# A change to a kernel

A Trainium2 kernel in Tile. Each change is traced through the code before it is run; then its result is given, and at the end why.

## The inputs

From the reference program:

~~~python
D_MODEL = 1024
BATCH = 1
SEQ = 512
DEPTH = 2
CHUNK = 64
Q_BLOCK = 128
N_EVEN = (DEPTH + 1) // 2
N_ODD = DEPTH // 2
DN_ALPHA = (2.0 * DEPTH) ** 0.25
DN_BETA = (8.0 * DEPTH) ** -0.25
LN_EPS = 1e-5
RMS_EPS = 1e-6
GLA_HEADS = 4
GLA_DK = 64
GLA_DV = 128
GLA_GATE_RANK = 16
GLA_TAU = 16.0
GLA_QK = GLA_HEADS * GLA_DK
GLA_V = GLA_HEADS * GLA_DV
GLA_SPLITS = (GLA_QK, GLA_QK, GLA_V, GLA_V, GLA_GATE_RANK)
GLA_IN = sum(GLA_SPLITS)
GLA_OFFSETS = tuple(int(o) for o in np.cumsum(GLA_SPLITS)[:-1])
RW_HEADS = 8
RW_N = 64
RW_W = RW_HEADS * RW_N
RW_DECAY_RANK = 64
RW_A_RANK = 64
RW_GATE_RANK = 160
RW_GN_EPS = 64e-5
RW_SPLITS = (RW_W, RW_W, RW_W, RW_DECAY_RANK, RW_A_RANK, RW_GATE_RANK)
RW_IN = sum(RW_SPLITS)
RW_OFFSETS = tuple(int(o) for o in np.cumsum(RW_SPLITS)[:-1])
EVEN_IN = GLA_IN + RW_IN
EVEN_MIX = GLA_V + RW_W
MLA_HEADS = 16
MLA_NOPE = 64
MLA_ROPE = 32
MLA_V = 64
MLA_Q_RANK = 768
MLA_KV_RANK = 256
MLA_MIX = MLA_HEADS * MLA_V
~~~

The reference program's inputs, by name, type and shape:

~~~text
x: float32 [1, 512, 1024]
positions: int32 [1, 512]
even_w_in: float32 [1, 1024, 3376]
gla_gate_w2: float32 [1, 16, 256]
gla_gate_b: float32 [1, 256]
gla_norm_g: float32 [1, 128]
rwkv_mu: float32 [1, 1824]
rwkv_w0: float32 [1, 512]
rwkv_w2: float32 [1, 64, 512]
rwkv_a0: float32 [1, 512]
rwkv_a2: float32 [1, 64, 512]
rwkv_g2: float32 [1, 160, 512]
rwkv_k_k: float32 [1, 512]
rwkv_k_a: float32 [1, 512]
rwkv_r_k: float32 [1, 8, 64]
rwkv_ln_g: float32 [1, 512]
rwkv_ln_b: float32 [1, 512]
even_w_out: float32 [1, 1024, 1024]
mla_w_in: float32 [1, 1024, 1056]
mla_q_norm_g: float32 [1, 768]
mla_w_q_b: float32 [1, 768, 1536]
mla_kv_norm_g: float32 [1, 256]
mla_w_kv_b: float32 [1, 256, 2048]
mla_w_out: float32 [1, 1024, 1024]
ffn_w_gate_up: float32 [2, 1024, 5632]
ffn_w_down: float32 [2, 2816, 1024]
ln_g: float32 [2, 2, 1024]
ln_b: float32 [2, 2, 1024]
~~~

## The kernel

This version passes the check below. Parts that the changes do not touch are left out, as marked.

~~~python
import math
import numpy as np
import concourse.bass as bass
import concourse.tile as tile
from concourse import mybir
F32 = mybir.dt.float32
F32R = mybir.dt.float32r
I32 = mybir.dt.int32
U32 = mybir.dt.uint32
AF = mybir.ActivationFunctionType
ALU = mybir.AluOpType
AX = mybir.AxisListType
PSUM = bass.MemoryType.PSUM
P = 128
S = 512
D = 1024
NK = D // P
CH = 64
# ... lines 19 to 28 left out
WID = [512, 512, 512, 512, 384, 384]
GROUPS = [(sum(WID[:j]), n) for j, n in enumerate(WID)]
class Cols:
    def __init__(self):
        self.off, self.parts, self.n = {}, [], 0
    def add(self, name, a):
        a = np.asarray(a)
        if a.ndim == 1:
            a = a.reshape(-1, P).T
        assert a.shape[0] == P, (name, a.shape)
        self.off[name] = (self.n, a.shape[1])
        self.parts.append(a)
        self.n += a.shape[1]
    def array(self):
        return np.ascontiguousarray(np.concatenate(self.parts, axis=1).astype(np.float32, copy=False))
def make_consts():
    c = Cols()
    p = np.arange(P)
    c.add("ident", np.eye(P))
# ... lines 48 to 66 left out
    tiles = [list(range(wl, wl + 64)) + list(range(al, al + 64)),
             list(range(gl, gl + 128)),
             list(range(gl + 128, gl + 160)) + list(range(glr, glr + 16))]
# ... lines 70 to 80 left out
def wblocks(w, tiles, width):
    K = w.shape[0]
    out = np.zeros((len(tiles), P, K // P, width), w.dtype)
    for i, cols in enumerate(tiles):
# ... lines 85 to 89 left out
def layout(inp):
    g = {k: np.asarray(v) for k, v in inp.items()}
    A = {}
    x = g["x"][0]
    A["x"] = np.ascontiguousarray(x)
    A["xT"] = np.ascontiguousarray(x.T)
    A["pos"] = np.ascontiguousarray(g["positions"])
    we = g["even_w_in"][0]
    A["w_even"] = wblocks(we, even_cols(), P)
    A["w_eo"] = kblocks(g["even_w_out"][0])
    A["w_mo"] = kblocks(g["mla_w_out"][0])
    rng = lambda a, n=P: list(range(a, a + n))
    for i in range(2):
        gu = g["ffn_w_gate_up"][i]
        for j, (c, n) in enumerate(GROUPS):
            b = np.stack([gu[:, c:c + n], gu[:, HID + c:HID + c + n]], axis=1)
            A[f"w_gu{i}{j}"] = np.ascontiguousarray(b.reshape(NK, P, 2 * n))
        A[f"w_dn{i}"] = kblocks(g["ffn_w_down"][i])
    wi = g["mla_w_in"][0]
    A["w_mi"] = wblocks(wi, [rng(QR), rng(QR + P)] + [rng(P * j) for j in range(6)], P)
    A["w_kpe"] = wblocks(wi, [rng(QR + KVR, 32)], 32)
# ... lines 111 to 113 left out
    A["w_q"] = wblocks(wq, nope + pe, P)
# ... lines 115 to 117 left out
    A["w_k"] = wblocks(wkv, [kn[256 * r:256 * r + 256] for r in range(4)], 256)
    A["w_v"] = np.ascontiguousarray(wkv[:, vv].reshape(2, P, 1024))
    t = np.arange(S)[None, :] // CH - 2 * np.arange(4)[:, None]
    A["bar"] = np.stack([(t == 0) * 1.0, (t == 1) * -1e30]).astype(np.float32)
    A["lng"] = np.ascontiguousarray(g["ln_g"].reshape(4, D))
    A["lnb"] = np.ascontiguousarray(g["ln_b"].reshape(4, D))
# ... lines 124 to 129 left out
    A["w_sm"] = sm
# ... lines 131 to 142 left out
    v.add("lnp", np.full((P, 1), 8 * math.log(2.0), np.float32))
# ... lines 144 to 147 left out
    A["vecs"] = v
    return A
class Ctx:
    @classmethod
    def of(cls, **k):
        c = cls()
        c.__dict__.update(k)
        return c
def gemm3(nc, out, wh, wl, xh, xl, first, last):
    nc.tensor.matmul(out, lhsT=wh, rhs=xh, start=first, stop=False)
    nc.tensor.matmul(out, lhsT=wh, rhs=xl, start=False, stop=False)
    nc.tensor.matmul(out, lhsT=wl, rhs=xh, start=False, stop=last)
def split(nc, h, l, src, eng=None):
    c = nc.scalar.copy(h, src)
    (eng or nc.vector).tensor_tensor(l, in0=src, in1=h, op=ALU.subtract)
    return c
def load_w(g, src, n, pool=None, eng=None):
# ... lines 165 to 167 left out
    nc.sync.dma_start(w[:, :n], src)
    h = pool.tile([P, 1024], F32R, tag="wh", name="wh", bufs=2)
    l = pool.tile([P, 1024], F32R, tag="wl", name="wl", bufs=2)
    split(nc, h[:, :n], l[:, :n], w[:, :n], eng)
    return h, l
def half_w(g, src, tag=None):
    nc = g.nc
    w = g.tp.tile([P, 512], F32, tag="w", name="w", bufs=3)
    h, l = (g.T(tag, n, dt=F32R) if tag else g.tp.tile([P, 512], F32R, tag=n, name=n, bufs=3) for n in ("wh", "wl"))
    nc.sync.dma_start(w, src)
    nc.scalar.copy(h, w)
    nc.gpsimd.tensor_tensor(l, in0=w, in1=h, op=ALU.subtract)
# ... lines 180 to 182 left out
def even_mixer(g, xh, xl, big, big2):
    nc = g.nc
    C, V = g.C, g.V
    tp = g.tp
    def T(tag, name, shape=(P, S), dt=F32):
        n = int(np.prod(shape[1:]))
        t = tp.tile([P, S], dt, tag=tag, name=name, bufs=g.slots[tag])[:, :n]
        if len(shape) == 3:
            t = t.rearrange("p (a b) -> p a b", b=shape[2])
        elif len(shape) == 4:
            t = t.rearrange("p (a b c) -> p a b c", b=shape[2], c=shape[3])
        return t
    def small(tag, shape, bufs=2):
        return tp.tile(list(shape), F32, tag=tag, name=tag, bufs=bufs)
    def ps(tag, n=""):
        return g.pp.tile([P, S], F32, tag=tag, name=f"ps_{tag[0]}{n}", bufs=g.banks[tag])
    g.T, g.small, g.ps = T, small, ps
    g.cb = ['c0', 'c1', 'c2', 'c2']
    def proj(i):
        ws = [half_w(g, g.I["w_even"][i][:, 512 * q:512 * q + 512]) for q in range(2)]
        o = ps("g")
        for k in range(NK):
            h, l = ws[k // 4]
            ks = slice(k % 4 * P, k % 4 * P + P)
            gemm3(nc, o, h[:, ks], l[:, ks], xh[:, k], xl[:, k], k == 0, k == NK - 1)
# ... lines 208 to 213 left out
    g.acc = [big[:, 3072:3584], big[:, 3584:4096]]
# ... lines 215 to 217 left out
    def load_x(k):
        t = T("S0", "xt")
        nc.sync.dma_start(t, g.I["xT"][k * P:(k + 1) * P, :])
        split(nc, xh[:, k], xl[:, k], t)
    def load_first(j, half):
        w, h, l = T("L", "fw"), T("S1", "fwh", dt=F32R), T("S2", "fwl", dt=F32R)
        nc.sync.dma_start(w, g.I["w_even"][j][:, half * 512:half * 512 + 512])
        split(nc, h, l, w)
        fw[j, half] = h, l
    first = [ps("g"), ps("g"), ps("c0")]
    for half in range(2):
# ... lines 229 to 232 left out
        for k in range(4 * half, 4 * half + 4):
            for j in range(3):
                h, l = fw[j, half]
                ks = slice(k % 4 * P, k % 4 * P + P)
                gemm3(nc, first[j], h[:, ks], l[:, ks], xh[:, k], xl[:, k], k == 0, k == NK - 1)
    g.load_consts()
    nc.sync.dma_start(wsm, g.I["w_sm"])
# ... lines 240 to 245 left out
    shift(first[0], *mu("mu_wa"), wa)
    nc.scalar.activation(wa[:64], wa[:64], AF.Tanh)
    g.sg = big2[:, 0, :S]
    shift(first[1], *mu("mu_g"), g.sg)
    nc.scalar.activation(g.sg, g.sg, AF.Sigmoid)
    o = first[2]
    g.sg2 = big2[:, 0, S:]
    nc.scalar.copy(g.sg2[32:48], o[32:48])
# ... lines 254 to 273 left out
    st = [Ctx() for i in range(4)]
    g.slow = 2.5
    def rproj(i):
        e = st[i]
        e.sw, e.av = sw[i], av[i]
        e.kT, e.rT, e.vT = T(f"S{i % 3}", "kT"), T(f"S{i % 3}", "rT"), T("E", "vT")
        for j, (t, n) in enumerate(((e.kT, "mu_k"), (e.rT, "mu_r"), (e.vT, "mu_v"))):
# ... lines 281 to 288 left out
    def gemms():
        yield 0
        for o in "0 1 2 k 3 v g".split():
# ... lines 292 to 320 left out
    def w_out():
        while not {"proj", "o0", "o1"} <= done:
            yield 1
        w = g.I["w_eo"]
        acc = [ps(t) for t in ("g", "g", "c1", "c1")]
        def part(t, k, wt, first, last):
            ts_ = slice(t * P, t * P + P)
            gemm3(nc, acc[t], xh[:, k, ts_], xl[:, k, ts_], *wt, k == first, k == last)
        def half(n, kb, tag=None):
            return [half_w(g, w[n, kb][:, 512 * q:512 * q + 512], tag) for q in range(2)]
        for kb in (2, 3, 0, 1):
            ws = half(0, kb)
            for q in range(2):
                k = 2 * kb + q
                while (f"o{k - 4}" if k > 3 else "oa") not in done:
                    yield 1
                split(nc, xh[:, k], xl[:, k], st[k - 4].out if k > 3 else g.oa[k])
# ... lines 338 to 341 left out
        nc.scalar.dma_start(x, g.I["x"].rearrange("(t p) d -> p t d", p=P))
        bs = g.cp.tile([P, 4, 2, 6], F32, tag="bs", name="bs", bufs=2)
        for t in range(4):
            residual(nc, x[:, t], acc[t], bs[:, t], 0)
        acc = [ps(t) for t in ("c0", "c0", "c2", "l")]
        norm = Norm(g, 0, x, bs)
        ws = {2 * kb + q: w for kb in (2, 3, 0, 1) for q, w in enumerate(half(1, kb, "S1" if kb > 1 else "S2"))}
        for t in range(4):
            for k in (4, 5, 6, 7, 0, 1, 2, 3):
                part(t, k, ws[k], 4, 3)
            residual(nc, x[:, t], acc[t], bs[:, t], 1)
            norm.scale(t)
            if t < 2:
                norm.turn(t, "g")
# ... lines 356 to 362 left out
def behind(g, ins, first):
    g.tc.add_manual_dep(ins.ins, first.ins.name, mybir.DependencyInfo(mybir.DependencyClass.NoSync, mybir.DependencyReason.DATA),
# ... lines 365 to 370 left out
    at = [0.0] * len(streams)
    mult = [1, 0.9, 0.7, 0.8, 1.5, 0.7, 1.6, 1]
    live = set(range(len(streams)))
# ... lines 374 to 388 left out
def rwkv_prep(g, e, i):
    nc = g.nc
    C, V, T, ps = g.C, g.V, g.T, g.ps
# ... lines 392 to 395 left out
    nc.vector.tensor_tensor(Wm, in0=cs, in1=e.sw, op=ALU.subtract)
# ... lines 397 to 406 left out
    nc.tensor.matmul(pss, lhsT=C("ones64"), rhs=sq, start=True, stop=True)
# ... lines 408 to 412 left out
    e.AR = AR = g.tp.tile([P, 2, S], F32, tag="AR", name="AR", bufs=2)
# ... lines 414 to 425 left out
    def tr(src):
        o = ps(g.cb[i], i)
        for j in range(4):
            nc.tensor.transpose(out=o[:, j * P:(j + 1) * P], in_=src[:, j * P:(j + 1) * P], identity=C("ident"))
        return o
    M = {}
    for src, n in ((Bt, "b"), (Kt, "k")):
        ma, mr = T(f"S{i % 3}", "Ma" + n, (P, 8, CH)), T(f"S{i % 3}", "Mr" + n, (P, 8, CH))
        def masked(h, ov):
            nc.vector.tensor_tensor(ma[:, 4 * h:4 * h + 4], in0=ov[:, :, 0], in1=bc(C("mS")[:, :CH].unsqueeze(1), [P, 4, CH]), op=ALU.mult)
            nc.vector.tensor_tensor(mr[:, 4 * h:4 * h + 4], in0=ov[:, :, 1], in1=bc(C("mS")[:, CH:].unsqueeze(1), [P, 4, CH]), op=ALU.mult)
        o = {}
        for hh in halves(g, i):
            o.update((h, ps(g.cb[i], i)) for h in hh)
            for c in range(NCH):
                for h in hh:
                    hs, cs_ = slice(64 * h, 64 * h + 64), slice(64 * (c % 2), 64 * (c % 2) + 64)
                    nc.tensor.matmul(o[h][cs_, (c // 2) * P:(c // 2 + 1) * P], lhsT=src[hs, c * CH:(c + 1) * CH],
# ... lines 444 to 447 left out
        if n == "b":
            tm = ss.rearrange("p (u t) -> p u t", t=CH)
            nc.vector.tensor_tensor(tm, in0=ma, in1=bc(C("m16").unsqueeze(1), [P, 8, CH]), op=ALU.mult)
# ... lines 451 to 462 left out
    nc.vector.tensor_tensor(e.Vt.rearrange("p (u v) -> p u v", v=CH), in0=ov, in1=bc(mn.unsqueeze(2), [P, 8, CH]), op=ALU.subtract)
    nc.scalar.copy(e.Btt, tr(Bt))
    nc.scalar.copy(e.Ktt, tr(Kt))
# ... lines 466 to 469 left out
    nc.tensor.matmul(pb, lhsT=C("ones64"), rhs=bq, start=True, stop=True)
# ... lines 471 to 480 left out
    for h in range(2):
        nc.scalar.copy(e.AM[h][:, :, 1, :], o.rearrange("p (h j v) -> p h j v", h=2, v=CH)[:, h])
    yield 2
def halves(g, i):
    return ((0, 1),) if g.banks[g.cb[i]] > 1 else ((0,), (1,))
# ... lines 486 to 489 left out
def bounce_in(g, src, dst):
    nc = g.nc
    d = g.dp.tile([8, 16, 8, 16], F32, tag="di", name="di", bufs=2)
    nc.sync.dma_start(d.rearrange("q r u t -> (q r) (u t)"), src.rearrange("p u t -> p (u t)"))
    for q in range(8):
        nc.sync.dma_start(dst[8 * q:8 * q + 8], d[q].transpose([1, 0, 2]))
def bounce_out(g, src, dst):
    nc = g.nc
    d = g.dp.tile([8, 8, 16, 16], F32, tag="do", name="do", bufs=4)
    nc.sync.dma_start(d.rearrange("q u r t -> (q u) (r t)"), src.rearrange("p r t -> p (r t)"))
    for q in range(8):
        nc.sync.dma_start(dst[16 * q:16 * q + 16], d[q].transpose([1, 0, 2]))
def rwkv_chunks(g, e, i):
    nc = g.nc
    C, T, ps, small, M = g.C, g.T, g.ps, g.small, e.M
# ... lines 505 to 520 left out
    m16 = bc(C("m16").rearrange("p (b t) -> p b t", t=16).unsqueeze(1), [P, 8, 4, 16])
    for d, s in ((D, Dc), (Dt, Dct)):
        nc.vector.tensor_tensor(d.rearrange("p u (b t) -> p u b t", t=16), in0=bc(s.unsqueeze(2), [P, 8, 4, 16]), in1=m16, op=ALU.mult)
    def off(nm):
        nc.vector.tensor_tensor(No, in0=M["ab"], in1=bc(C(nm).unsqueeze(1), [P, 8, CH]), op=ALU.mult)
# ... lines 526 to 532 left out
    nc.scalar.copy(W, prod(No, D))
# ... lines 534 to 539 left out
    nc.scalar.copy(W, prod(No, D))
# ... lines 541 to 544 left out
    for h in range(2):
# ... lines 546 to 551 left out
        nc.scalar.copy(x.rearrange("p j a n -> p (j a n)"), o)
# ... lines 553 to 574 left out
    def state_finish(par, ov, sel):
        nc.vector.tensor_tensor(sel(GT), in0=ov[:, :, 0, :], in1=bc(C("eye64").unsqueeze(1), [P, 4, CH]), op=ALU.add)
# ... lines 577 to 582 left out
    def out_finish(par, ov, sel):
        nc.vector.tensor_tensor(sel(RR), in0=ov[:, :, 0, :],
                                in1=e.R.rearrange("p (j q n) -> p j q n", q=2, n=CH)[:, :, par, :], op=ALU.add)
        nc.scalar.copy(sel(e.Y), ov[:, :, 1, :])
# ... lines 587 to 606 left out
def rwkv_out(g, e, i):
    nc = g.nc
    C, V, T, ps = g.C, g.V, g.T, g.ps
# ... lines 610 to 613 left out
    nc.tensor.matmul(pv, lhsT=C("ones64"), rhs=sq, start=True, stop=True)
# ... lines 615 to 635 left out
def gla_begin(g, pz):
    nc = g.nc
    V, T = g.V, g.T
    L = [Ctx(), Ctx()]
    for i, e in enumerate(L):
# ... lines 641 to 645 left out
        nc.vector.scalar_tensor_tensor(z, in0=z, scalar=0.0, in1=m, op0=ALU.min, op1=ALU.subtract)
# ... lines 647 to 651 left out
def gla_projections(g, L, proj, done):
    nc = g.nc
    T = g.T
    g.v, g.gate = [], []
    def keys():
        for i, e in enumerate(L):
# ... lines 658 to 660 left out
            nc.scalar.copy(e.k, proj(16 + 2 * i))
            yield 5 * g.slow
        done.add("gk")
    def plain(dst, c, name):
        for i in range(4):
            t = T("L" if name == "gv" else "S1", name)
            nc.scalar.copy(t, proj(c + i))
# ... lines 668 to 671 left out
def gla_scores(g, L):
    nc = g.nc
    C, T, ps = g.C, g.T, g.ps
    acc = [a.rearrange("p (c t) -> p c t", t=CH) for a in g.acc]
    for a in acc:
        nc.gpsimd.memset(a, 0.0)
    for n, m in enumerate((0, 32, 16, 8, 4, 2, 1)):
        msk = bc((C("eye64") if m == 0 else C(f"lv{m}")).unsqueeze(1), [P, NCH, CH]).bitcast(U32)
        for i, e in enumerate(L):
            if m == 0:
                ql, kl = e.q, e.k
            else:
# ... lines 684 to 688 left out
                nc.vector.tensor_tensor(dd[:, :, 1], in0=b3[:, :, 1], in1=ref, op=ALU.subtract)
                nc.vector.tensor_tensor(dd[:, :, 0], in0=ref, in1=b3[:, :, 0], op=ALU.subtract)
# ... lines 691 to 700 left out
            nc.vector.copy_predicated(cols(acc[i]), cols(msk), cols(o.rearrange("p (c t) -> p c t", t=CH)))
            yield 2.5
def gla_states(g, L):
    nc = g.nc
    C, T, ps = g.C, g.T, g.ps
# ... lines 706 to 708 left out
    def turn(h, o, i, one):
        if h:
            nc.tensor.transpose(out=o, in_=i, identity=one)
        else:
            nc.tensor.matmul(o, lhsT=i, rhs=one, start=True, stop=True)
    for i, e in enumerate(L):
        ke = T("v", "ke")
        nc.vector.tensor_tensor(ch(ke), in0=bc(ch(e.b)[:, :, CH - 1:CH], [P, NCH, CH]), in1=ch(e.b), op=ALU.subtract)
# ... lines 717 to 719 left out
        for c in range(NCH):
            for h in range(2):
                turn(h, p[hs[1 - h], c * CH:(c + 1) * CH], ke[hs[h], c * CH:(c + 1) * CH], C("ident")[hs[h], hs[h]])
        kt = T("v", "kt", (P, NCH, CH))
        nc.scalar.copy(kt.rearrange("p c t -> p (c t)"), p)
# ... lines 725 to 727 left out
        for r in range(2):
            p = ps("l")
            for j in range(4):
                for h in range(2):
                    turn(h, p[hs[1 - h], j * P:(j + 1) * P], g.v[2 * i + h][:, (4 * r + j) * CH:(4 * r + j + 1) * CH], C("ident"))
            for h in range(2):
                (nc.vector.tensor_copy if h else nc.scalar.copy)(SV[h][r][hs[1 - h]], p[hs[1 - h]].rearrange("p (c v) -> p c v", v=P))
            yield 3
        for r in range(2):
# ... lines 737 to 740 left out
            for c in range(4 * r, min(4 * r + 4, NCH - 1)):
                for h in range(2):
                    st, nx, kv = SV[h][r][hs[h], c % 4], SV[h][(c + 1) // 4][hs[h], (c + 1) % 4], o[hs[h], c % 4 * P:c % 4 * P + P]
                    if c == 0:
                        nc.gpsimd.memset(st, 0.0)
                        nc.scalar.copy(nx, kv)
# ... lines 747 to 751 left out
        for h in range(2):
# ... lines 753 to 755 left out
            nc.gpsimd.tensor_copy(qa[hs[1 - h]].rearrange("p c t -> p (c t)"), g.acc[i][hs[1 - h]])
        yield 2
def gla_silu(g):
    table(g, "natural_log_exp_and_others", [g.nc.scalar.activation(t, t, AF.Silu) for t in g.gate])
def gla_out(g, L):
    nc = g.nc
    C, V, T, ps = g.C, g.V, g.T, g.ps
# ... lines 763 to 765 left out
    for j in range(4):
# ... lines 767 to 773 left out
        nc.scalar.copy(o, p)
        nc.scalar.activation(sq, o, AF.Square)
        nc.vector.tensor_reduce(ms[:, 0, j], in_=hv(sq), axis=AX.X, op=ALU.add)
        yield 2
    g.oa = [T("L", "go") for hd in range(4)]
    nc.vector.tensor_scalar(ms[:, 0], in0=ms[:, 0], scalar1=1.0 / 128, scalar2=RMS_EPS, op0=ALU.mult, op1=ALU.add)
    rsqrt(g, ms[:, 1], ms[:, 0], ms[:, 2])
    for j in range(4):
        on = out[j]
        nc.vector.tensor_tensor(hv(on), in0=hv(on), in1=bc(ms[:, 1, j].unsqueeze(2), [P, 4, P]), op=ALU.mult)
        pt = ps("c2" if j % 2 else "l")
        for hd in range(4):
            nc.tensor.transpose(out=pt[:, hd * P:(hd + 1) * P], in_=on[:, hd * P:(hd + 1) * P], identity=C("ident"))
        ts_ = slice(j * P, j * P + P)
        for hd in range(4):
            nc.vector.scalar_tensor_tensor(g.oa[hd][:, ts_], in0=pt[:, hd * P:(hd + 1) * P], scalar=V("gla_g"), in1=g.gate[hd][:, ts_],
                                           op0=ALU.mult, op1=ALU.mult)
        yield 3
# ... lines 792 to 798 stand in the diff
    def step(self, ns):
        if self.gen is None:
            return
        self.credit += ns
        while self.credit > 0:
            try:
                self.credit -= next(self.gen)
            except StopIteration as e:
                self.gen, self.result = None, e.value
                return
    def finish(self):
        self.step(1e12)
        return self.result
def residual(nc, x, p, bs, n):
    y = x[:, n * 512:(n + 1) * 512]
    nc.vector.scalar_tensor_tensor(y, in0=y, scalar=ALPHA, in1=p, op0=ALU.mult, op1=ALU.add)
    nc.vector.bn_stats(bs[:, n], y)
class Norm:
    def __init__(self, g, li, xt, bs, final=None):
        self.g, self.xt, self.bs, self.final = g, xt, bs, final
        self.gb = g.cp.tile([P, 2, D], F32, tag="gb", name="gb")
        g.nc.sync.dma_start(self.gb[:, 0], g.I["lng"][li].partition_broadcast(P))
        g.nc.sync.dma_start(self.gb[:, 1], g.I["lnb"][li].partition_broadcast(P))
    def scale(self, t):
# ... lines 823 to 828 left out
        cols = [slice(512 * q, 512 * q + 512) for q in range(2)]
        for c in cols:
            y = self.xt[:, t, c]
            nc.vector.scalar_tensor_tensor(y, in0=y, scalar=mv[:, 0:1], in1=gb[:, 0, c], op0=ALU.subtract, op1=ALU.mult)
        nc.vector.reciprocal(rs, rs)
        for c in cols:
            y = self.xt[:, t, c]
            nc.vector.scalar_tensor_tensor(y, in0=y, scalar=rs, in1=gb[:, 1, c], op0=ALU.mult, op1=ALU.add)
            if self.final is not None:
                nc.sync.dma_start(self.final[t * P:(t + 1) * P, c], y)
    def turn(self, t, tag="s"):
        g, nc = self.g, self.g.nc
        for q in range(2):
            p = g.pp.tile([P, S], F32, tag=tag, name="ps_s", bufs=2)
            for j in range(4):
# ... lines 844 to 855 stand in the diff
    norm = Norm(g, li, xt, bs, final)
    for n in range(2):
        acc = [g.pp.tile([P, S], F32, tag="g", name="ps_g", bufs=4) for t in range(4)]
        def part(t, kb, a, hl):
            for q, (h, l) in enumerate(hl):
                k = 2 * kb + q
                ts_ = slice(t * P, t * P + P)
                gemm3(nc, acc[t], a[q][0][:, ts_], a[q][1][:, ts_], h, l, k == 0, k == nk - 1)
        def halves(h, l):
            return [(h[:, :512], l[:, :512]), (h[:, 512:], l[:, 512:])]
        nl = late if n else 2
        for kb in range(nb - nl):
            hl = halves(*load_w(g, w[n, kb], 1024))
            a = rows(n, kb)
            for t in range(4):
                part(t, kb, a, hl)
                yield 1300, 2 * kb + 1
        hls, as_ = [], []
        for i in range(nl):
            kb = nb - nl + i
            as_.append(rows(n, kb))
            if n == 0:
                hls.append(halves(*load_w(g, w[n, kb], 1024)))
                continue
            r = g.wp.tile([P, 1024], F32, tag="w", name="w", bufs=2)
            nc.sync.dma_start(r, w[n, kb])
            hls.append(park(i))
            for q, (h, l) in enumerate(hls[i]):
                split(nc, h, l, r[:, 512 * q:512 * q + 512])
        for t in range(4):
            for i in range(nl):
                part(t, nb - nl + i, as_[i], hls[i])
# ... lines 888 to 893 stand in the diff
def run(gen):
    while True:
        try:
            next(gen)
        except StopIteration as e:
            return e.value
class Hidden:
    def __init__(self, pool):
        self.pool, self.tiles = pool, {}
    def make(self, i, name="hid", dt=F32):
        return self.pool.tile([P, GROUPS[i][1] // P, S], dt, tag=f"hid{i}", name=name)
    def tile(self, i):
        if i not in self.tiles:
            self.tiles[i] = self.make(i)
        return self.tiles[i]
    def row(self, k):
        i = next(i for i, (c, n) in enumerate(GROUPS) if k < (c + n) // P)
        return self.tile(i)[:, k - GROUPS[i][0] // P]
    def park(self, i):
        t = self.make(i, "park", F32R)
        return [(t[:, 2 * q], t[:, 2 * q + 1]) for q in range(2)]
def ffn(g, i, hid, ep):
    nc = g.nc
    tp = g.tp
    xh, xl = g.xh, g.xl
    def E(name):
        return ep.tile([P, S], F32, tag="e", name=name, bufs=10)
    Sh, Sl = (tp.tile([P, 3, 4, 256], F32R, name=n) for n in ("Sh", "Sl"))
    def place(t, S_, name):
# ... lines 923 to 947 stand in the diff
        count[0] += 1
        if spare and count[0] % 3 == 0:
            if not third:
                third.extend(hid.make(4 + r, "third", F32R).rearrange("p m s -> p (m s)") for r in range(2))
            hl = third
        else:
            hl = [g.wp.tile([P, 1024], F32R, tag=t, name=t, bufs=2) for t in ("wh", "wl")]
# ... lines 955 to 965 stand in the diff
                    for u in range(2):
                        for a in range(2 - b):
                            nc.tensor.matmul(acc[u][:, :n], lhsT=A_[a][:, k, P * u:P * u + P], rhs=w[:, q], start=first and k + a + b == 0,
                                             stop=k + b == 4, skip_group_check=True)
    def blocks(j):
# ... lines 971 to 993 stand in the diff
                return {"P1": B11, "P2": B21, "P3": B22}[name]
            if name == "P6":
# ... lines 996 to 1003 stand in the diff
            if name == "P7":
                sub(B12, B22, B12)
                return B12
            sub(T2[k2], B21, T2[k2])
            return T2[k2]
        def add(name, u, x, o=None):
# ... lines 1010 to 1037 stand in the diff
                    d.w = add(name, u, d.u)
                elif name == "P7":
# ... lines 1040 to 1046 stand in the diff
                    nc.vector.tensor_tensor(d.v, in0=d.v, in1=d.u, op=ALU.mult)
        def turn(half):
            for u in range(2):
                y = (e[u].w, e[u].v)[half]
                t = 2 * half + u
                p = g.pp.tile([P, S], F32, tag="s", name="ps_s", bufs=2)[:, :n]
# ... lines 1053 to 1080 stand in the diff
            x.step("P7", more)
# ... lines 1082 to 1088 stand in the diff
    sc = g.tp.tile([P, S], F32, tag="rope", name="rope")
    n = [0]
    def t():
        n[0] += 1
        return sc[:, n[0] * CH - CH:n[0] * CH]
    def ts(o, a, s1, op0, s2=None, op1=None):
        nc.gpsimd.tensor_scalar(o, in0=a, scalar1=s1, scalar2=s2, op0=op0, **({"op1": op1} if op1 is not None else {}))
    def tt(o, a, b, op):
        nc.gpsimd.tensor_tensor(o, in0=a, in1=b, op=op)
    def rnd(o, a, e):
        M = float(1.5 * 2.0 ** (23 + e))
        ts(o, a, M, ALU.add)
        ts(o, o, -M, ALU.add)
    r, pn, w, T, lo = t(), t(), t(), t(), t()
    ts(r, g.pos, g.C("freq"), ALU.mult)
    from fractions import Fraction
    inv2pi = Fraction(1, 2) / Fraction(31415926535897932384626433832795028841971693993751058209749445923, 10 ** 64)
    first = True
    for e in (19, 7, -5):
        yield 1
        rnd(pn, r, e)
        tt(r, r, pn, ALU.subtract)
# ... lines 1111 to 1117 left out
        for cc, frac in ((c1, True), (c2, False)):
# ... lines 1119 to 1122 left out
            if first:
# ... lines 1124 to 1127 left out
            tt(T, T, w, ALU.subtract)
            if first:
                ts(lo, pn, float(c3), ALU.mult)
            first = False
# ... lines 1132 to 1140 left out
    for ph in (0.25, 0.0):
        yield 1
        a = t()
        if ph:
            ts(a, T, ph, ALU.add)
            rnd(w, a, 0)
            tt(a, a, w, ALU.subtract)
# ... lines 1148 to 1151 left out
        tt(a, a, w, ALU.subtract)
        turns.append(a)
    tabs = []
    for b in turns:
        yield 4
        a = g.tp.tile([P, S], F32, tag="sin", name="sin", bufs=2)[:, :CH]
# ... lines 1158 to 1163 left out
def mla(g, xh, xl, tabs, x):
    nc = g.nc
    C, V = g.C, g.V
    tp = g.tp
    def T(tag, n=S, dt=F32):
        return tp.tile([P, S], dt, tag="t", name=tag, bufs=g.nt)[:, :n]
    def ps(tag, n=""):
        return g.pp.tile([P, S], F32, tag=tag, name=f"ps_{tag[0]}{n}", bufs={"g": 4, "s": 2, "t": 1, "o": 1}[tag])
    def fm(src, K, ah, al, n=P):
        h, l = load_w(g, src, K * n)
# ... lines 1174 to 1180 left out
    def rope(p, n, outs):
# ... lines 1182 to 1185 left out
        for i, o in enumerate(outs):
            rs = slice(32 * i, 32 * i + 32)
            nc.vector.tensor_tensor(o, in0=a[rs], in1=b[rs], op=ALU.add)
    cos, sin = (tp.tile([P, S], F32, name=n) for n in ("cos", "sin"))
    for o, d in zip((cos, sin), tabs):
        for q in range(4):
            nc.sync.dma_start(o[32 * q:32 * q + 32], bc(d.unsqueeze(1), [16, 2, S]))
    nc.gpsimd.tensor_scalar(sin, in0=sin, scalar1=C("sgn"), scalar2=None, op0=ALU.mult)
    Vv = tp.tile([P, 4, 1024], F32, tag="Vv", name="Vv")
    ones = tp.tile([P, P], F32, name="ones")
    nc.gpsimd.memset(ones, 1.0)
    def first():
        ws = []
        for j in range(4):
            if j < 2:
                h, l = load_w(g, g.I["w_mi"][j], 1024, None, nc.gpsimd)
# ... lines 1202 to 1204 left out
            nc.sync.dma_start(w, g.I["w_mi"][j])
            ws.append([(T("wh", dt=F32R), T("wl", dt=F32R)) for q in range(2)])
            for q, (h, l) in enumerate(ws[j]):
                split(nc, h, l, w[:, 512 * q:512 * q + 512], nc.gpsimd)
        o = [ps("g") for j in range(4)]
        for half in range(2):
            ts_ = slice(half * 256, half * 256 + 256)
            for j in range(4):
                for k in range(NK):
                    h, l = ws[j][k // 4]
                    ks = slice(k % 4 * P, k % 4 * P + P)
                    gemm3(nc, o[j][:, ts_], h[:, ks], l[:, ks], xh[:, k, ts_], xl[:, k, ts_], k == 0, k == NK - 1)
        return o
    def compress(i, n, gname, o):
        hs, ls, sq = [], [], T("csq")
        for j in range(n):
            p = o[j] if j < len(o) else fm(g.I["w_mi"][i + j], NK, X(xh), X(xl))
# ... lines 1222 to 1224 left out
            nc.vector.scalar_tensor_tensor(l, in0=p, scalar=V(gname, j), in1=h, op0=ALU.mult, op1=ALU.subtract)
# ... lines 1226 to 1230 left out
    def token_rstd(sq, width, scale):
# ... lines 1232 to 1234 left out
        r = tp.tile([P, 8], F32, tag="rstd", name="rstd", bufs=2)
# ... lines 1236 to 1241 left out
    o = first()
    kh, kl, ksq = compress(0, 2, "kv_g", o[:2])
    p = fm(g.I["w_kpe"][0], NK, X(xh), X(xl), 32)
# ... lines 1245 to 1255 left out
    def token_values():
        wv = [load_w(g, g.I["w_v"][k], 1024) for k in range(2)]
# ... lines 1258 to 1265 left out
    def queries_keys():
        for r in range(4):
            if r == 1:
                yield from token_values()
            Q = tp.tile([100, 4, S], F32, tag="Q", name="Q", bufs=2)
            K = tp.tile([100, 4, S], F32, tag="K", name="K", bufs=2)
            nc.sync.dma_start(Q[96:100], bc(g.I["bar"][0].unsqueeze(1), [4, 4, S]))
            nc.sync.dma_start(K[96:100], bc(g.I["bar"][1].unsqueeze(1), [4, 4, S]))
            nc.gpsimd.tensor_copy(K[64:96], bc(kpe[64:96].unsqueeze(1), [32, 4, S]))
            h, l = load_w(g, g.I["w_k"][r], 512)
# ... lines 1276 to 1284 left out
            for j in (8 + r, 2 * r, 2 * r + 1):
                h, l = load_w(g, g.I["w_q"][j], 6 * P)
# ... lines 1287 to 1291 left out
                if j < 8:
                    nc.scalar.copy(Q[0:64, 2 * (j % 2)], p[0:64])
                    nc.scalar.copy(Q[0:64, 2 * (j % 2) + 1], p[64:128])
# ... lines 1295 to 1298 left out
    mh, ml = xh, xl
    PT, pr = {}, {}
    def scores(h, qb):
        nk = (qb + 1) * P
        Q, K = QK[h // 4]
        p = ps("s")
        nc.tensor.matmul(p[:, :nk], lhsT=Q[:, h % 4, qb * P:(qb + 1) * P], rhs=K[:, h % 4, :nk], start=True, stop=True)
        mx = tp.tile([P, 4], F32, tag="mx", name="mx", bufs=8)
        nc.vector.tensor_reduce(mx[:, 0:1], in_=p[:, :nk], axis=AX.X, op=ALU.max)
        sc = qs[:, 2 * qb:2 * qb + 1]
        nc.vector.tensor_scalar(mx[:, 1:2], in0=mx[:, 0:1], scalar1=sc, scalar2=-1.0, op0=ALU.mult, op1=ALU.mult)
        e = pr[h, qb] = T("pr", nk)
        nc.scalar.activation(e, p[:, :nk], AF.Exp, bias=mx[:, 1:2], scale=sc, accum_out=mx[:, 2:3])
        nc.vector.reciprocal(mx[:, 3:4], mx[:, 2:3])
        nc.vector.tensor_scalar(e, in0=e, scalar1=mx[:, 3:4], scalar2=None, op0=ALU.mult)
    def turn(h, qb):
        if qb == 0:
            PT[h] = [T("PT") for kb in range(4)]
        pt = ps("t")
        e = pr.pop((h, qb))
        for kb in range(qb + 1):
            nc.tensor.transpose(out=pt[:, kb * P:(kb + 1) * P], in_=e[:, kb * P:(kb + 1) * P], identity=C("ident"))
        for kb in range(qb + 1):
            (nc.scalar.copy if kb % 2 else nc.vector.tensor_copy)(PT[h][kb][:, qb * P:(qb + 1) * P], pt[:, kb * P:(kb + 1) * P])
    def values(h):
        hp, e = h // 2, h % 2
        if e == 0:
            return
        o = ps("o")
        t = [PT.pop(h - 1), PT.pop(h)]
        for kb in range(4):
            for e in range(2):
                nc.tensor.matmul(o[64 * e:64 * e + 64, kb * P:], lhsT=Vv[:, kb, (h - 1 + e) * 64:(h + e) * 64], rhs=t[e][kb][:, kb * P:],
                                 start=kb == 0, stop=kb == 3)
        split(nc, mh[:, hp], ml[:, hp], o)
        if g.dbg:
            d = T("dbg")
            nc.vector.tensor_copy(d, o)
            nc.sync.dma_start(g.O["om"][hp], d)
    qk = queries_keys()
# ... lines 1339 to 1345 stand in the diff
            yield ns
            if k >= 3:
                return
    dn = None
    units = [(h, qb) for h in range(16) for qb in range(4)]
    LAG = 2
    for n in range(len(units) + LAG + 1):
        if n < len(units):
            h, qb = units[n]
            if qb == 0 and h % 4 == 0:
                while len(QK) <= h // 4:
                    qk.step(1000)
            scores(h, qb)
        if 0 <= n - LAG < len(units):
            turn(*units[n - LAG])
        if n - LAG - 1 >= 0 and units[n - LAG - 1][1] == 3:
            values(units[n - LAG - 1][0])
        if n >= 48 and dn is None:
            dn = Background(downs())
        (dn or qk).step(1800 if n < 6 else 1000)
    dn.finish()
    return down
def body(tc, I, O, coff, voff, dbg=False):
    nc = tc.nc
    g = Ctx()
    g.table = None
    g.nc, g.tc, g.I, g.O, g.dbg = nc, tc, I, O, dbg
    from contextlib import ExitStack
    with ExitStack() as es:
        cp = g.cp = es.enter_context(tc.tile_pool(name="cp", reuse_waits="tile", bufs=1))
        g.dp = es.enter_context(tc.tile_pool(name="dp", bufs=1, space=bass.MemoryType.DRAM))
        cst = cp.tile([P, I["cst"].shape[1]], F32, name="cst")
        vec = cp.tile([P, I["vec"].shape[1]], F32, name="vec")
        def load_consts():
            nc.sync.dma_start(vec, I["vec"])
            nc.sync.dma_start(cst, I["cst"])
            pi = cp.tile([P, CH], I32, name="pi")
            for b in range(8):
                nc.sync.dma_start(pi[16 * b:16 * b + 16], I["pos"][0, b * CH:(b + 1) * CH].partition_broadcast(16))
# ... lines 1385 to 1387 left out
        g.C = lambda n: cst[:, coff[n][0]:coff[n][0] + coff[n][1]]
        g.V = lambda n, i=0: vec[:, voff[n][0] + i:voff[n][0] + i + 1]
        g.vec, g.voff = vec, voff
        xh = g.xh = cp.tile([P, NK, S], F32R, name="xh")
        xl = g.xl = cp.tile([P, NK, S], F32R, name="xl")
        big = cp.tile([P, 4 * D], F32, tag="x", name="big")
        big2 = cp.tile([P, 2, D], F32, tag="gb", name="big2")
        g.slots = {"E": 4, "S0": 14, "S1": 14, "S2": 14, "L": 8, "v": 2}
        g.banks = dict(g=2, c0=2, c1=2, c2=1, l=1)
        g.sink = None
        with tc.tile_pool(name="tp0", reuse_waits="tile", bufs=1) as tp, tc.tile_pool(name="ps_tp0", bufs=1, space=PSUM) as g.pp:
            g.tp = tp
# ... lines 1400 to 1404 left out
        g.wp = es.enter_context(tc.tile_pool(name="wp", reuse_waits="tile", bufs=1))
        g.pp = es.enter_context(tc.tile_pool(name="pp", reuse_waits="tile", bufs=1, space=PSUM))
        def down(hid, i, li, left, beside=None, **kw):
            late = 4
            S_ = g.tp.tile([P, 4 * late, S], F32R, name="late")
            def rows(n, kb):
                if beside:
                    beside.step(1)
                if n == 0 and kb == 2:
                    for f in left:
                        f()
                i_ = kb - (NH // 2 - late)
                if n and i_ >= 0:
                    hl = [(S_[:, 4 * i_ + q], S_[:, 4 * i_ + 2 + q]) for q in range(2)]
                else:
                    h, l = (g.tp.tile([P, 1024], F32R, tag=t, name=t, bufs=2) for t in ("ah", "al"))
                    hl = [(h[:, 512 * q:512 * q + 512], l[:, 512 * q:512 * q + 512]) for q in range(2)]
                for q in range(2):
                    g.copied = split(nc, *hl[q], hid.row(2 * kb + q))
                return hl
            run(down_ln(g, I[f"w_dn{i}"], NH, rows, x, li, late=late, park=hid.park, **kw))
# ... lines 1426 to 1437 stand in the diff
                tabs = rope.finish()
            dump("x1")
        g.nt = 30
        with tc.tile_pool(name="tp2", reuse_waits="tile", bufs=1) as tp:
            g.tp = tp
            down2 = mla(g, xh, xl, tabs, x)
# ... lines 1444 to 1458 stand in the diff
    import concourse.bacc as bacc
    from concourse.bass_utils import run_bass_kernel_spmd
    arrays = layout(inputs)
    vecs, consts = arrays.pop("vecs"), make_consts()
    arrays["vec"], arrays["cst"] = vecs.array(), consts.array()
    nc = bacc.Bacc("TRN2", target_bir_lowering=False, num_devices=1)
    I = {k: nc.dram_tensor("in_" + k, a.shape, mybir.dt.from_np(a.dtype), kind="ExternalInput").ap() for k, a in arrays.items()}
    out = nc.dram_tensor("out_x", (S, D), F32, kind="ExternalOutput").ap()
    with tile.TileContext(nc) as tc:
        body(tc, I, {"out": out}, consts.off, vecs.off)
    r = run_bass_kernel_spmd(nc, [{"in_" + k: a for k, a in arrays.items()}], core_ids=[0])
    return r.results[0]["out_x"].reshape(1, S, D)
~~~

## The check

Each version is built for the chip and then run in the instruction-level simulator with its race detector on. The run must end, and the outputs must be finite and agree with the reference within bounds. A version can fail by a data race, a semaphore race, a deadlock, NaN or inf, wrong values, a read of memory that it has not written, or a refusal by the build. The simulator fills memory that was never written with NaN and refuses most reads of bytes that still belong to an earlier tile. Tile gives a tile its slot at its first write; tiles of one tag take their slots in the order in which the code first writes them, while other ready work may be reordered; a deadlock over slots is found when the kernel is built.

## Change 1, to the kernel above

~~~diff
--- before.py
+++ after.py
@@ -792,7 +792,6 @@
     if g.dbg:
         for hd in range(4):
             nc.sync.dma_start(g.O["oa"][hd], g.oa[hd])
-LOW = ("PD", "DD", "DD"), ("PP", "PP", "PP")
 class Background:
     def __init__(self, gen):
         self.gen, self.credit, self.result = gen, 0.0, None
@@ -844,12 +843,11 @@
                 k = 4 * q + j
                 nc.tensor.transpose(out=p[:, j * P:(j + 1) * P], in_=self.xt[:, t, k * P:(k + 1) * P], identity=g.C("ident"))
             p = p.rearrange("p (j t) -> p j t", t=P)
-            if g.sink and t > 1:
-                g.sink(t, q, p)
+            if g.sink and g.sink(t, q, p):
                 continue
             sl = (slice(None), slice(4 * q, 4 * q + 4), slice(t * P, t * P + P))
             split(nc, g.xh[sl], g.xl[sl], p)
-def down_ln(g, w, nk, rows, xt, li, final=None, late=4, park=None):
+def down_ln(g, w, nk, rows, xt, li, final=None, late=4, park=None, between=None):
     nc = g.nc
     nb = nk // 2
     bs = g.cp.tile([P, 4, 2, 6], F32, tag="bs", name="bs", bufs=2)
@@ -888,6 +886,8 @@
             residual(nc, xt[:, t], acc[t], bs[:, t], n)
             if n:
                 norm.scale(t)
+                if between and t == 3:
+                    between()
                 if final is None:
                     norm.turn(t)
             yield 2600, nk
@@ -923,25 +923,43 @@
         return {"P1": t[:, :4, :256], "P2": t[:, 4:, :256], "P4": t[:, 4:, 256:], "P7": t[:, :4, 256:],
                 "P5": S_[:, 0], "P6": S_[:, 1], "P3": S_[:, 2]}[name]
     A = {n: (place(xh, Sh, n), place(xl, Sl, n)) for n in ("P1", "P2", "P3", "P4", "P5", "P6", "P7")}
-    full = [{n: hid.row(8 + 4 * u + i).rearrange("p (k t) -> p k t", t=P) for i, n in enumerate(("P1", "P2", "P7", "P6"))} for u in range(2)]
+    full = {}
+    def whole(u):
+        if u not in full:
+            t = [hid.make(i, "full") for i in ((4, 5) if u else (3,))]
+            rows = [t[i // 3][:, i % 3] if u else t[0][:, i] for i in range(4)]
+            full[u] = {n: r.rearrange("p (k t) -> p k t", t=P) for n, r in zip(("P1", "P2", "P7", "P6"), rows)}
+        return full[u]
+    def keep(u, q, p):
+        nc.scalar.copy(whole(u)["P2" if q else "P1"], p)
+    def again(x):
+        for u in range(2):
+            for q in range(2):
+                p = g.pp.tile([P, S], F32, tag="s", name="ps_s", bufs=2)
+                for i in range(4):
+                    k = 4 * q + i
+                    nc.tensor.transpose(out=p[:, i * P:(i + 1) * P], in_=x[:, u, k * P:(k + 1) * P], identity=g.C("ident"))
+                keep(u, q, p.rearrange("p (j t) -> p j t", t=P))
     def sink(t, q, p):
+        if t < 2:
+            keep(t, q, p)
+            return False
         u = t % 2
-        f = full[u]
-        def out(n, src, eng=None):
-            split(nc, *(A[n][r][:, :, P * u:P * u + P] for r in range(2)), src, eng)
-        n = "P2" if q else "P1"
-        nc.gpsimd.tensor_tensor(f[n], in0=A[n][0][:, :, P * u:P * u + P], in1=A[n][1][:, :, P * u:P * u + P], op=ALU.add)
+        f = whole(u)
+        def out(n, src):
+            split(nc, *(A[n][r][:, :, P * u:P * u + P] for r in range(2)), src)
         if q == 0:
             nc.vector.tensor_tensor(f["P7"], in0=f["P1"], in1=p, op=ALU.subtract)
         else:
             nc.vector.tensor_tensor(f["P6"], in0=p, in1=f["P7"], op=ALU.subtract)
+            out("P4", p)
             out("P6", f["P6"])
             nc.vector.tensor_tensor(f["P1"], in0=f["P6"], in1=f["P1"], op=ALU.add)
             out("P5", f["P1"])
-            out("P7", f["P7"], nc.gpsimd)
+            out("P7", f["P7"])
             nc.vector.tensor_tensor(f["P2"], in0=f["P2"], in1=f["P6"], op=ALU.subtract)
             out("P3", f["P2"])
-            out("P4", p)
+        return True
     third = []
     count = [0]
     def parts(n, spare):
@@ -955,11 +973,11 @@
         return [x[:, :2 * n].rearrange("p (q n) -> p q n", q=2) for x in hl]
     def banks(chain):
         return [g.pp.tile([P, S], F32, tag=t, name="ps_g", bufs=4 if t == "g" else 1) for t in ("to" if chain else "gg")]
-    def product(name, n, source, acc, first=True, spare=True, eng="DD"):
+    def product(name, n, source, acc, first=True, spare=True):
         A_ = A[name]
         for k2 in range(2):
             h, l = parts(n, spare)
-            split(nc, h, l, source(k2), nc.gpsimd if eng[k2] == "P" else nc.vector)
+            split(nc, h, l, source(k2))
             for b, w in enumerate((h, l)):
                 for q in range(2):
                     k = 2 * k2 + q
@@ -971,23 +989,30 @@
         c, n = GROUPS[j]
         w = g.I[f"w_gu{i}{j}"]
         out = {}
-        def load(r, q):
-            if (r, q) == (0, 0) and j != 1:
+        def place(r, q, early=False):
+            if early:
+                b = [hid.tile(0)[:, 2 * k2:2 * k2 + 2] for k2 in range(2)]
+            elif (r, q) == (0, 0) and j != 1:
                 b = [g.wp.tile([P, 1024], F32, tag="w", name="w", bufs=2)[:, :2 * n].rearrange("p (k n) -> p k n", k=2) for k2 in range(2)]
             else:
                 t = tp.tile([P, 2048], F32, tag="raw", name="raw", bufs=4)[:, :4 * n].rearrange("p (k n) -> p k n", k=4)
                 b = [t[:, 0:2], t[:, 2:4]]
+            out[r, q] = b
+        def load(r, q, early=False):
+            if early or (r, q) not in out:
+                place(r, q, early)
             for k in range(4):
-                nc.sync.dma_start(b[k // 2][:, k % 2], w[4 * r + k][:, q * n:q * n + n])
-            out[r, q] = b
-        return out, load
+                nc.sync.dma_start(out[r, q][k // 2][:, k % 2], w[4 * r + k][:, q * n:q * n + n])
+        return out, place, load
     def group(j):
         c, n = GROUPS[j]
-        B, load = blocks(j)
+        B, place, load = blocks(j)
         e = [Ctx(), Ctx()]
         acc, T2 = {}, []
-        def sub(o, a, b):
-            nc.gpsimd.tensor_tensor(o, in0=a, in1=b, op=ALU.subtract)
+        def sub(o, a, b, eng=nc.gpsimd):
+            eng.tensor_tensor(o, in0=a, in1=b, op=ALU.subtract)
+        def row(name, u, i):
+            return (hid.row(4 + 2 * i + u) if j == 1 else E(name))[:, :n]
         def source(name, k2):
             B11, B12, B21, B22 = (B[r, q][k2] if (r, q) in B else None for r in range(2) for q in range(2))
             if name in ("P1", "P2", "P3"):
@@ -996,8 +1021,9 @@
                 if not T2:
                     tt = g.cp.tile([P, 2, D], F32, tag="gb", name="tt").rearrange("p a b -> p (a b)")
                     T2.extend(tt[:, 2 * k * n:2 * k * n + 2 * n].rearrange("p (k n) -> p k n", k=2) for k in range(2))
-                sub(B11, B12, B11)
-                sub(T2[k2], B22, B11)
+                eng = nc.gpsimd if j else nc.vector
+                sub(B11, B12, B11, eng)
+                sub(T2[k2], B22, B11, eng)
                 return T2[k2]
             if name == "P5":
                 return B11
@@ -1010,28 +1036,18 @@
             o = E(name)[:, :n] if o is None else o
             nc.vector.tensor_tensor(o, in0=acc[name][u][:, :n], in1=x, op=ALU.add)
             return o
-        def step(name, spare=True, eng="DD"):
+        def step(name, spare=True):
             chained = {"P2": "P1", "P4": "P7"}.get(name)
-            if chained in acc:
-                acc[name] = acc[chained]
-            else:
-                acc[name] = banks(name in ("P1", "P2") and not (j == 1 and name == "P1"))
-                chained = None
-            product(name, n, lambda k2: source(name, k2), acc[name], chained is None, spare, eng)
+            acc[name] = acc[chained] if chained else banks(name == "P1" and j != 1)
+            product(name, n, lambda k2: source(name, k2), acc[name], chained is None, spare)
             for u in range(2):
                 d = e[u]
                 if name == "P1":
-                    d.s1 = E("s1")[:, :n]
+                    d.s1 = row("s1", u, 0)
                     nc.scalar.copy(d.s1, acc[name][u][:, :n])
-                    if j == 1:
-                        acc.pop("P1", None) if u else None
                 elif name == "P2":
-                    if chained:
-                        d.g = E("g")[:, :n]
-                        nc.scalar.activation(d.g, acc[name][u][:, :n], AF.Silu)
-                    else:
-                        d.g = add(name, u, d.s1)
-                        nc.scalar.activation(d.g, d.g, AF.Silu)
+                    d.g = row("g", u, 1)
+                    nc.scalar.activation(d.g, acc[name][u][:, :n], AF.Silu)
                 elif name == "P6":
                     d.u = add(name, u, d.s1)
                 elif name == "P5":
@@ -1040,7 +1056,7 @@
                     d.v = add(name, u, d.w)
                 elif name == "P3":
                     add(name, u, d.w, d.w)
-                    nc.gpsimd.tensor_tensor(d.w, in0=d.w, in1=d.g, op=ALU.mult)
+                    nc.vector.tensor_tensor(d.w, in0=d.w, in1=d.g, op=ALU.mult)
                 else:
                     add(name, u, d.u, d.u)
                     nc.scalar.activation(d.u, d.u, AF.Silu)
@@ -1053,28 +1069,40 @@
                 for m in range(n // P):
                     nc.tensor.transpose(out=p[:, m * P:(m + 1) * P], in_=y[:, m * P:(m + 1) * P], identity=g.C("ident"))
                 nc.scalar.copy(hid.tile(j)[:, :, t * P:(t + 1) * P], p.rearrange("p (m t) -> p m t", t=P))
-        return Ctx.of(load=load, step=step, turn=turn)
+        return Ctx.of(B=B, place=place, load=load, step=step, turn=turn)
+    gs = [group(j) for j in range(len(GROUPS))]
+    def load():
+        for r, q in ((0, 0), (1, 0), (0, 1), (1, 1)):
+            gs[0].place(r, q)
+        gs[1].place(0, 0)
+        gs[0].load(0, 0)
+        gs[1].load(0, 0)
+        gs[0].load(1, 0)
+        gs[1].load(1, 0, True)
+        for r, q in ((0, 1), (1, 1)):
+            gs[0].load(r, q)
+    def begin():
+        gs[0].step("P1", False)
     def work():
-        gs = [group(j) for j in range(len(GROUPS))]
-        for r, q in ((0, 0), (1, 0), (0, 1), (1, 1)):
-            gs[0].load(r, q)
-        gs[1].load(0, 0)
+        gs[1].step("P1", False)
+        gs[0].step("P2", False)
+        gs[1].step("P2", False)
+        del gs[1].B[1, 0]
         last = len(gs) - 1
         for j, x in enumerate(gs):
             more = j < 4
-            if j != 1:
-                x.step("P1", more and j > 0, LOW[i][0] if j == 0 else "DD")
-            if j == 0:
-                gs[1].step("P1", False, LOW[i][1])
-            else:
+            if j:
+                if j > 1:
+                    x.step("P1", more)
+                gs[j - 1].step("P4", more)
                 gs[j - 1].turn(0)
-                gs[j - 1].step("P4", more)
                 for r, q in ((1, 0), (0, 1), (1, 1)):
                     x.load(r, q)
-            x.step("P2", more and j > 0, LOW[i][2] if j == 0 else "DD")
+                if j > 1:
+                    x.step("P2", more)
+            x.step("P6", more)
             if j:
                 gs[j - 1].turn(1)
-            x.step("P6", more)
             x.step("P5", more)
             if 0 < j < last:
                 gs[j + 1].load(0, 0)
@@ -1082,7 +1110,7 @@
             x.step("P3", more)
         gs[last].step("P4", False)
         return [lambda h=h: gs[last].turn(h) for h in range(2)]
-    return sink, work
+    return Ctx.of(sink=sink, again=again, load=load, begin=begin, work=work)
 def rope_tables(g):
     nc = g.nc
     tp = g.cp
@@ -1339,7 +1367,7 @@
     while not QK:
         next(qk)
     qk = Background(qk)
-    down = down_ln(g, g.I["w_mo"], NK, lambda n, kb: [(mh[:, k], ml[:, k]) for k in (2 * kb, 2 * kb + 1)], x, 2, park=lambda i: g.park(i))
+    down = down_ln(g, g.I["w_mo"], NK, lambda n, kb: [(mh[:, k], ml[:, k]) for k in (2 * kb, 2 * kb + 1)], x, 2, park=lambda i: g.park(i), between=lambda: g.between())
     ahead = [0]
     def downs():
         for ns, k in down:
@@ -1426,12 +1454,16 @@
         with tc.tile_pool(name="tp1", reuse_waits="tile", bufs=1) as tp:
             hid = Hidden(tp)
             with tc.tile_pool(name="tu1", reuse_waits="tile", bufs=1) as g.tp:
-                g.sink, work = ffn(g, 0, hid, tp)
+                f = ffn(g, 0, hid, tp)
+                f.load()
+                f.again(x)
+                f.begin()
+                g.sink = f.sink
                 for t in (2, 3):
                     g.norm.turn(t)
                 g.sink = None
                 dump("x0")
-                left = work()
+                left = f.work()
             with tc.tile_pool(name="td1", reuse_waits="tile", bufs=1) as g.tp:
                 rope = Background(rope_tables(g))
                 down(hid, 0, 1, left, rope)
@@ -1444,15 +1476,18 @@
         with tc.tile_pool(name="tp3", reuse_waits="tile", bufs=1) as tp:
             hid = Hidden(tp)
             with tc.tile_pool(name="tu3", reuse_waits="tile", bufs=1) as g.tp:
-                g.sink, work = ffn(g, 1, hid, tp)
+                f = ffn(g, 1, hid, tp)
+                g.sink = f.sink
                 def places(i):
                     if i:
                         return hid.park(i - 1)
                     return [tuple(tp.tile([P, S], F32R, tag="e", name="park", bufs=10) for r in range(2)) for q in range(2)]
                 g.park = places
+                g.between = lambda: (f.load(), f.begin())
                 run(down2)
+                g.sink = None
                 dump("x2")
-                left = work()
+                left = f.work()
             with tc.tile_pool(name="td3", reuse_waits="tile", bufs=1) as g.tp:
                 down(hid, 1, 3, left, final=O["out"])
 def kernel(**inputs):
~~~

### Trace

1. Hunks in order.
- `LOW` goes.
- `Norm.turn`: the sink sees all four t.
- `down_ln`: `between()` at n=1, t=3.
- `full` becomes new tiles on tags hid3 (u=0) and hid4, hid5 (u=1). `keep` and `again` are new; `again` uses PSUM tag "s".
- `product` loses `eng`.
- `place` splits from `load`; `early` stages weights in `hid.tile(0)`.
- `row` puts group 1's s1 and g in `hid.row(4..7)`. `sub` gets an engine.
- `step` always chains P2 on P1 and P4 on P7.
- New `load`, `begin`, and a new order in `work`.
- `body` calls these. FFN 1 calls them through `g.between`.

2. `whole`. Group 3 is 512 wide, so its tile is [P,4,S], four rows. Groups 4 and 5 are 384 wide, three rows each; `t[i // 3][:, i % 3]` gives hid4 rows 0..2 and hid5 row 0. All in range. `keep` writes P1 (q=0) and P2 (q=1) for t=0,1 by a ScalarE copy from PSUM, which is legal. At t=2,3, P7 is written at q=0 and P6 at q=1, each before its read. In FFN 0 `again` does this before `g.norm.turn(2)`. In FFN 1 the sink does it at t<2.

3. Does `out("P4", p)`, moved first, damage anything? P4 is `t[:, 4:, 256:]` of xh/xl, token blocks 2 and 3. With the sink set, `Norm.turn`'s own split skips those blocks (`return True`). Earlier readers are `part(t, ...)`, emitted before `norm.turn(t)`. P1 reads `t[:, :4, :256]`, written by turns 0 and 1, which fall through on `return False`. At `between()` (t=3) both are written. The columns are disjoint.

4. Slots of hid3..5 in FFN 1, bufs=1. `places(1..3)` parks on hid0..2, and `places(0)` on "e". `full` takes hid3..5 as first tiles, last read at turn 3. `third` takes hid4 and hid5 only when `spare`. `begin` and the first three steps of `work` pass False, so the first `third` write follows the sink. `hid.tile(4)` is first written in `gs[4].turn(0)` at j=5, and `more` is False from j=4, so `third` is finished by then.

5. Early staging. `gs[1].load(1, 0, True)` writes `hid.tile(0)` rows 0..3, each [P,512], with n=512. In FFN 1 it waits for the hid0 park, whose last read is `part(3, ...)`, emitted before `between()`. The four loads follow on the sync queue. `gs[1].step("P2")` reads these rows, and `gs[0].turn(0)` at j=1 overwrites the same tile later: a tracked write after read. `del gs[1].B[1, 0]` makes `x.load(1, 0)` at j=1 place a fresh raw tile, which P4 later reads.

6. `row`. For j=1, s1 lands in rows 4,5 and g in rows 6,7, which are `hid.tile(1)` rows 0..3. s1 is last read in group 1's P6 and g in its P3, both at j=1. `gs[1].turn(0)` writes that tile at j=2, after both. The hid1 park is released after `part(3)`, before the first write.

7. Tag "raw", bufs=4. The tile() order is g0(1,0), g0(0,1), g0(1,1), g1(0,0). The first-write order is g1(0,0), g0(1,0), g0(0,1), g0(1,1). Four tiles, four slots.
- j=1 loads g1(1,0), g1(0,1), g1(1,1) after `gs[0].step("P4")`. All three group 0 tiles are dead: B21 after P4, B12 after P7, B22 after P3. g1(0,0) lives to P5.
- j=2: B11 is on "w", and the three new tiles follow `gs[1].step("P4")`. Same pattern to j=5.
No write waits on a later reader.

8. Tag "w", bufs=2. g0(0,0) takes both slots. In FFN 1 the previous holders `r` were split before the t loop. g2(0,0) loads at j=1 after P5, long after group 0's P5 freed them.

9. PSUM in FFN 1 at `between()`. `banks(True)` gives "t" and "o", one bank each, free after attention. Total stays g4 + s2 + t + o = 8 banks. `acc[3]` was read by `residual` already.
- g0 P1 on t,o; `d.s1` copies the partial sum; g0 P2 continues with `first` False and is drained by Silu.
- g1 P1 takes two "g" banks and holds them to g1 P2. Only g0 P2 (t,o) lies between.
- j=0: P6 two, P5 two, P7 two held, P3 two. Peak four.
- j=2: P1 on t,o, `gs[1]` P4 on its held "g" banks, P2 on t,o. Peak "g" is two here.
Each accumulator has its own bank, so no `start` clears another open group's bits. The Trainium skill, "PSUM — Partial Sum Buffer", allows a synchronised read in the middle of a group. The `turn` transposes use "s".

10. Tag "e", bufs=10. After the prologue group 0 holds s1 and g: 4. P6 adds u: 6, s1 dies: 4. P5 adds w: 6. P7 adds v: 8.
- j=1: g0 holds g(dead after P3), so u, w, v: 6. turn(0) frees w: 4. g1 P6: 6. turn(1) frees v; u died at P4. Low.
- j=2: g1 holds u, w, v: 6. P1 adds s1: 8. P4 kills u, turn(0) kills w: 4. P2: 6. P6: 8, then turn(1).
Peak 8 of 10, with every new tile preceded in code by its release. The four "e" parks are dead at `between()`.

11. Tag "gb". `tt` is first written in P6 and last read in P4 of the same group. Order is `gs[j-1].step("P4")` then `x.step("P6")`. For group 0 the Norm's `gb` is last read in `norm.scale(3)`, earlier.

12. Tags wh/wl. `parts(n, False)` alternates two slots per tag; each split's matmuls follow it directly. In FFN 1 the last `load_w` tiles were consumed before the t loop.

13. Values. Is B11 read before P6 overwrites it? g0 P1 is in `begin`, g1 P1 at the start of `work`, both before their P6. For j>1, P1 precedes P6. P2 reads B21 unmodified; P7 changes B12 after P6 read it. P1+P2 in PSUM equals the removed `add(name, u, d.s1)`. `f["P1"]` now holds the exact transpose rather than hi+lo.

14. Engines. `sub` on VectorE reads SBUF tiles all starting at partition 0. The `d.w` multiply moves to VectorE, SBUF only. The removed GpSimd add carried no hand-written wait. `out` writes float32r through `split` on ScalarE and VectorE. In FFN 0, `again` reads `x[:, u]`, scaled in place by `norm.scale(t)` inside `w_out`. `g.between` is set before `run(down2)`; the steps taken inside `mla` reach n=1, t=3 only afterwards, given `if k >= 3: return`. The other `down_ln` calls have `between=None`. No tag grows in size.

15. Weighing. No fault followed from any step. The riskiest new access is the early load into `hid.tile(0)` and the later overwrite by `gs[0].turn(0)`, closed by `gs[1].step("P2", False)` coming first and `del gs[1].B[1, 0]` sending the reload to a fresh raw tile. A slot deadlock from the sync queue ordering is the next risk, and steps 5, 7 and 8 found no cycle. The version is expected to pass.

Verdict before the run: it passes the check (chance of passing: 77 in 100).

### Result

The version passed the check.

## Why change 1 passed

A near version deadlocked:

~~~text
DeadlockException: Deadlock detected!
Tile raw_4669 (needed by I-4670, InstDMACopy from kernel.py::1004) is waiting for a slot of tag 'raw' (without tag= or offset=, a tile's tag is its name) of pool 'tu1' (bufs=4); all of that tag's slots are held by raw_4215, raw_4216, raw_4217, raw_4218.
Tile third_4466 (needed by I-4471, InstTensorCopy from kernel.py::161) is waiting for a slot of tag 'hid4' of pool 'tp1' (bufs=1); all of that tag's slots are held by hid_4262.
Tile wh_4545 (needed by I-4548, InstTensorCopy from kernel.py::161) is waiting for a slot of tag 'wh' (without tag= or offset=, a tile's tag is its name) of pool 'wp' (bufs=2); all of that tag's slots are held by wh_4485, wh_4509.
[cut]
~~~

From that version to this one:

~~~diff
--- before.py
+++ after.py
@@ -927,6 +927,7 @@
     def whole(u):
         if u not in full:
-            full[u] = {n: hid.row(12 + 4 * u + i).rearrange("p (k t) -> p k t", t=P)
-                       for i, n in enumerate(("P1", "P2", "P7", "P6"))}
+            t = [hid.make(i, "full") for i in ((4, 5) if u else (3,))]
+            rows = [t[i // 3][:, i % 3] if u else t[0][:, i] for i in range(4)]
+            full[u] = {n: r.rearrange("p (k t) -> p k t", t=P) for n, r in zip(("P1", "P2", "P7", "P6"), rows)}
         return full[u]
     def keep(u, q, p):
~~~

The weakest place was where the staging rows of `whole` live. The near version took them with `hid.row(12 + 4 * u + i)`. `Hidden.tile` caches, so rows 16 to 19 made the lasting hid4 tile (rows 16 to 18) and hid5 tile (row 19) early: `keep` first wrote hid4 (P1, row 16), and the sink first wrote hid5 (P6, row 19) in turn 3. Tile gives a slot at the first write, and the message shows tag 'hid4' has bufs=1. That tile stays live until `down` reads it. `third`, made by `hid.make(4 + r, "third", F32R)`, needs the same slots inside `work`, which must finish before `down`. The message names this wait: third_4466 waits for 'hid4', held by hid_4262. The 'wh' and 'raw' waits are likely queued behind it.

This version uses `hid.make(i, "full")`, which is not cached. Those tiles die at the sink's last reads: the hid3 tile in turn 2, the hid4 and hid5 tiles in turn 3. `third` follows, and the lasting `hid.tile(4)` is first written at j=5, after `more = j < 4` has stopped the use of `third`. The rule comes from the code and the message: on a one-slot tag, a tile's last read or write must not depend on, or be held behind, the next tile's first write.

The passing kernel used rows 8 to 15, tags hid2 and hid3, which `third` never takes. The near version's deadlock was found at the build, so no program reached a chip.

The trace in hindsight. The forecast was right. Step 4 decided it: `full`, then `third`, then `hid.tile(4)` take hid4 in that order. The final step ranked the early load into `hid.tile(0)` above this. Step 4's "last read at turn 3" is false for the hid3 tile, which serves u=0 and is last read in turn 2.

Step 10's "Peak 8 of 10" holds: u is last read in P4, by `nc.vector.tensor_tensor(d.v, in0=d.v, in1=d.u, op=ALU.mult)`, and `turn` reads only w and v. Its counts for j=1 are false. P4 comes before `turn(0)`, so 2 tiles are live after `turn(0)` and 4 after group 1's P6, not 4 and 6.

The pass settles the slot doubts on raw, w, e and gb.

To carry over. When scratch data is moved onto a single-slot tag, check whether the accessor returns a cached long-lived tile or makes a fresh one. List every tile of that tag in first-write order and confirm that no tile's last read or write depends on, or is held behind, the next one's first write.
